# A change to a kernel

A Trainium2 kernel in raw Bass. Each change is traced through the code before it is run; then its result is given, and at the end why.

## The inputs

From the reference program:

~~~python
D_MODEL = 1024
BATCH = 1
SEQ = 256
DEPTH = 1
PLE_DIM = 256
SGU_CHUNK = 128
SGU_GROUPS = 8
SGU_WIDTH = D_MODEL
SGU_GROUP_DIM = SGU_WIDTH // SGU_GROUPS
ATT_HEADS = 16
HEAD_DIM = 64
ATT_WIDTH = ATT_HEADS * HEAD_DIM
MOBA_BLOCK = 256
MOBA_TOPK = 3
Q_CHUNK = 64
REL_BUCKETS = 32
REL_MAX_DIST = 1024
D_FF = 4 * D_MODEL
EPS = 1e-6
SPLITS = (SGU_WIDTH, SGU_WIDTH, ATT_WIDTH, ATT_WIDTH, ATT_WIDTH, D_MODEL, D_MODEL)
IN_COLS = sum(SPLITS)
_gather_blocks = jax.vmap(jax.vmap(lambda blocks, idx: blocks[idx]))
SSD_HEAD_DIM = 64
D_SSD = D_MODEL
SSD_HEADS = D_SSD // SSD_HEAD_DIM
SSD_GROUPS = 2
SSD_STATE = 128
CONV_K = 4
SSD_CHUNK = 128
CONV_CH = D_SSD + 2 * SSD_GROUPS * SSD_STATE
ATTN_HEAD_DIM = 64
D_ATTN = D_MODEL
ATTN_Q_HEADS = D_ATTN // ATTN_HEAD_DIM
ATTN_KV_HEADS = 2
Q_PER_KV = ATTN_Q_HEADS // ATTN_KV_HEADS
D_KV = ATTN_KV_HEADS * ATTN_HEAD_DIM
WINDOW = 128
ATTN_SCALE = ATTN_HEAD_DIM ** -0.5
D_MIX = D_SSD + D_ATTN
MOE_GROUPS = 8
TOP_K = 2
def setup_inputs(seed=0):
    out = dict(first_inputs(seed))
    for name, value in second_inputs(seed + 1).items():
        if name != "x":
            out[name + "_2"] = value
    return out
def setup_inputs(seed=0):
    import zlib
    import numpy as np
    out = dict(_drawn_inputs(seed))
    spreads = {}
    factors = {'ln_v_g': 3.988,
     'ln_v_b': 6.666,
     'norm_ple_g': 5.083,
     'conv_b_2': 2.727,
     'd_skip_2': 6.491,
     'ssd_norm_2': 3.778,
     'attn_sinks_2': 5.111,
     'attn_norm_2': 2.793,
     'norm_ffn_2': 4.178,
     'norm_final_2': 2.818}
    for name, (base, spread) in spreads.items():
        noise = np.random.default_rng([zlib.crc32(name.encode()), seed]).standard_normal(out[name].shape)
        drawn = base * np.exp(spread * noise) if base else spread * noise
        out[name] = __import__('jax').numpy.asarray(drawn.astype(out[name].dtype))
    for name, factor in factors.items():
        out[name] = (out[name] * factor).astype(out[name].dtype)
    return out
~~~

## The kernel

This version passes the check below. Parts that the changes do not touch are left out, as marked.

~~~python
from contextlib import ExitStack
import math
import numpy as np
import concourse.bass as bass
from concourse import mybir
F32 = mybir.dt.float32
F32R = mybir.dt.float32r
I32 = mybir.dt.int32
ALU = mybir.AluOpType
ACT = mybir.ActivationFunctionType
AX_X = mybir.AxisListType.X
P = 128
D = 1024
S = 256
MT = S // P
KT = D // P
HEADS, DH = 16, 64
# ... lines 18 to 24 left out
TAPS = 4
NE, EG = 64, 8
# ... lines 27 to 35 left out
Q_SCALE = DH ** -0.5
PANELS = ([("v", 0), ("v", 1), ("u", 0), ("u", 1), ("q", 0), ("q", 1), ("k", 0), ("k", 1),
# ... lines 38 to 42 left out
NP = len(PANELS)
AT = {panel: p for p, panel in enumerate(PANELS)}
# ... lines 45 to 60 left out
def program(nc, x_in, p_in, norm_mix_g, w_in, w_sgu, b_sgu, ln_v_g, ln_v_b, rel_bias, w_out, norm_ffn_g,
# ... lines 62 to 68 left out
    def panel_source(kind, j):
# ... lines 70 to 78 left out
        if kind in ("ff2", "wo2"):
            w, rows, half = {"ff2": w_ff2, "wo2": w_out_2}[kind], D * (j // 2), 512 * (j % 2)
# ... lines 81 to 87 left out
    with ExitStack() as ctx:
# ... lines 89 to 99 left out
        raw, w_split, h_both, _, heT, pick_r, pick_g, put, gates_seen, slots, hT = in_turn(
# ... lines 101 to 105 left out
        hid_hi, hid_lo, _, merged_lo, t_hi, t_lo, xeT, _, minus_ident, scales, h_e, y_lo, y_hi, areas = in_turn(
# ... lines 107 to 115 left out
        ident = sb("ident", [P, P])
# ... lines 117 to 124 left out
        stats = sb("stats", [P, 16])
# ... lines 126 to 135 left out
        def area(n, k=1):
            return areas[:, n:n + k, :].rearrange("p a n -> p (a n)")
        def rows_area(n):
            return area(n).rearrange("p (m c) -> p m c", m=MT)
        def cols_area(n, tiles=KT):
# ... lines 141 to 155 left out
        p_rows = area(8)[:, 1024:1536].rearrange("p (m c) -> p m c", m=MT)
        pT_hi, pT_lo = hid_hi[:, 0:2, :], hid_lo[:, 0:2, :]
        p_proj = rows_area(9)
        gate_rows = rows_area(5)
        q2T, xraw, xc, sz = (cols_area(0), area(1, 2)[:, 0:CT * (S + TAPS - 1)].rearrange("p (c t) -> p c t", c=CT),
                             area(3, 2)[:, 0:CT * S].rearrange("p (c t) -> p c t", c=CT), rows_area(5))
        scale_row = area(6)[:, 0:S]
        xtok, xdt, y, att = rows_area(6), rows_area(7), rows_area(8), rows_area(9)
        k2T = area(4)[:, 1024:1280]
# ... lines 165 to 170 stand in the diff
        cbm = sb("cbm_all", [P, 512])[:, :].rearrange("p (m g l) -> p m g l", m=MT, g=2)
        dts = dts_all[:, :].rearrange("p (n m h) -> p n m h", n=16, m=MT)
        t_all = rows_area(1)
        gains = rows_area(5)
        routerw = area(4)[:, 512:512 + KT * (EG + NE)].rearrange("p (k n) -> p k n", k=KT)
        pick = pick_r[:, :, :, :].bitcast(F32)
        diagonals = scales[:, 0:MT * P].rearrange("p (m c) -> p m c", m=MT)
        gate_of_slot = stats[:, 12:13]
        logits = area(3)[:, 0:144].rearrange("p (m e) -> p m e", m=MT)
# ... lines 180 to 193 left out
        banks = [four_banks[b // 4][:, b % 4, :] for b in range(8)]
# ... lines 195 to 200 left out
        w_rounded, w_ready = sem("w_rounded"), sem("w_ready")
# ... lines 202 to 207 left out
        squares, mean_ready, root_ready, rstd_ready = sem("squares"), sem("mean_ready"), sem("root_ready"), sem("rstd_ready")
        xn_a, xn_d, turned, hT_a, hT_d = sem("xn_by_scalar"), sem("xn_by_vector"), sem("turned"), sem("hT_by_scalar"), sem("hT_by_vector")
# ... lines 210 to 215 left out
        merged, x_ready, hid_squared, hid_rounded, hid_ready = (sem("merged"), sem("x_ready"), sem("hid_squared"),
# ... lines 217 to 221 left out
        x_turned, xtok_a, xtok_d, xdt_ready = sem("x_turned"), sem("xtok_by_scalar"), sem("xtok_by_vector"), sem("xdt_ready")
# ... lines 223 to 230 left out
        sums_stored, sums_spread, skipped = sem("sums_stored"), [sem(f"sums_spread_{m}") for m in range(MT)], sem("skipped")
        diag_made, diag_taken, xde_ready, state_made, state_ready, off_made = (sem("diag_made"), sem("diag_taken"), sem("xde_ready"),
                                                                               sem("state_made"), sem("state_ready"), sem("off_made"))
        y_gated = sem("y_gated")
        t_made, t_rounded, t_ready, routed, route_max, route_exp, marks_ready, ranks_made, marks_done = (
            sem("t_made"), sem("t_rounded"), sem("t_ready"), sem("routed"), sem("route_max"), sem("route_exp"), sem("marks_ready"), sem("ranks_made"), sem("marks_done"))
        pair_landed = {(w, half): sem(f"{w}_{half}_landed") for w in ("gate", "odd_gate", "up", "down")
# ... lines 238 to 242 left out
        left_made, half_projected, half_added = sem("left_made"), sem("half_projected"), sem("half_added")
# ... lines 244 to 249 left out
        downed, ye_a, ye_d, scattered = sem("downed"), sem("ye_by_scalar"), sem("ye_by_vector"), sem("scattered")
# ... lines 251 to 254 left out
        last_landed = {w: sem(f"last_quarter_of_{w}_landed") for w in ("up", "down")}
        def col(name, k):
            return cols[:, ROWS[name][0] + k:ROWS[name][0] + k + 1]
        def linker(eng, step):
            count = [0]
            def link(ins):
                count[0] += 1
                ins.then_inc(step, 1)
                eng.wait_ge(step, count[0])
# ... lines 264 to 290 left out
        def parts(p):
            k, n = shape(p)
            n += HEADS if PANELS[p][0] == "kv2" else 0
            return [w_split[:, 1 - p % 2, i, 0:k * n].rearrange("p (k n) -> p k n", k=k) for i in range(2)]
        def expert_panel(w, e, odd):
            s = {"up": 0, "down": 2, "gate": 4}[w] + e
            place = area(6 + 2 * e, 2) if w == "gate" and not odd else slots[:, s, :]
            return place.rearrange("p (k n) -> p k n", k=4 if w == "down" else 8)
        TURNS = [(xn, "norm_mix_g"), (None, None), (x, "norm_ffn_g"), (x, "norm_ple_g"),
                 (x, "norm_mix_2"), (att, "attn_norm"), (y, "ssd_norm"), (x, "norm_ffn_2")]
        T_MIX, T_MERGED, T_FFN, T_PLE, T_MIX2, T_ATT, T_SSD, T_FFN2 = range(8)
        def turns_before(t):
            return 4 * (t - (t > T_MERGED))
# ... lines 304 to 309 stand in the diff
        def turn_bank(t, b):
            if t in (T_FFN, T_MIX2):
                return banks[pair_of(AT["wo" if t == T_FFN else "pg", b // 2]) + b % 2]
            if t == T_PLE:
                return banks[2 - pair_of(AT["pg", 0]) + b % 2]
            if t == T_MIX:
                return banks[(5, 6, 7, 4)[b]]
            if t == T_ATT:
# ... lines 318 to 344 left out
        def _(sp):
            sp.dma_start(x[:, :, :], x_in[0].rearrange("(m p) c -> p m c", p=P)).then_inc(x_loaded, 16)
            for q in range(2 * NP):
                p, (kind, j) = q // 2, PANELS[q // 2]
                k = shape(p)[0] // 2
                if q >= RAW:
                    sp.wait_ge(w_ready, q - RAW + 1)
                rows, source = slice(k * (q % 2), k * (q % 2) + k), panel_source(kind, j)
                if kind == "q2":
                    for group in range(2):
                        sp.dma_start(loaded(q)[:, :, S * group:S * group + S], source[group][:, rows, :]).then_inc(landed[q % RAW], 16)
                elif loads(q) == 2:
                    for e in range(2):
                        sp.dma_start(loaded(q)[DH * e:DH * e + DH], source[e][:, rows, :]).then_inc(landed[q % RAW], 16)
                else:
                    sp.dma_start(loaded(q), source[:, rows, :]).then_inc(landed[q % RAW], 16)
                if q == 0:
                    load_rows(sp, ("norm_mix_2", "conv_w", "conv_b", "ssd_norm", "attn_norm", "norm_ffn_2"))
                if q == 1:
                    sp.dma_start(table[0:BUCKETS, :], rel_bias).then_inc(table_loaded, 16)
                    sp.dma_start(area(6)[0:BUCKETS + 1, 0:LINE], bucket_of_line).then_inc(table_loaded, 16)
                    sp.dma_start(w_s, w_sgu[0].rearrange("g t s -> t g s")).then_inc(ws_loaded, 16)
                if q == 3:
                    sp.dma_start(ln_vecs[:, 0, :], ln_v_g.to_broadcast([P, D])).then_inc(ln_loaded, 16)
                    sp.dma_start(ln_vecs[:, 1, :], ln_v_b.to_broadcast([P, D])).then_inc(ln_loaded, 16)
                    sp.dma_start(b_row.rearrange("p g t -> p (g t)"),
                                 b_sgu.rearrange("a g t -> a (g t)").to_broadcast([P, D])).then_inc(ln_loaded, 16)
                if q == 11:
                    for n, v in enumerate((dt_bias, a_log, d_skip, attn_sinks)):
                        sp.dma_start(heads4[:, n, :], v.to_broadcast([P, HEADS])).then_inc(heads_loaded, 16)
                    sp.dma_start(dtw[:, :, :], columns(w_in_2, 2560, HEADS)).then_inc(dtw_loaded, 16)
            def load(w, i, pair, odd, beyond, closing=False):
                weights, used = {"gate": (w_gate, gated), "up": (w_up, upped), "down": (w_down, downed)}[w]
                tokens = [None if beyond is None else tokens_of(pair, e) for e in range(2)]
# ... lines 379 to 404 stand in the diff
                def next_load(w, i):
                    load(w, first + i, i, i % 2, beyond)
                with sp.Fori(0, EARLY // 2) as j:
                    for n in (0, 1):
                        for w, ahead in (("gate", 2), ("up", 1), ("down", 1)):
                            load(w, 2 * j + n + ahead + first, 2 * j + n + ahead, (n + ahead) % 2, beyond)
                for i in (EARLY + 1, EARLY + 2):
                    next_load("up", i)
                    next_load("gate", i + 1)
                    next_load("down", i)
                next_load("up", EARLY + 3)
                next_load("down", EARLY + 3)
                for i in range(EARLY + 4, PAIRS - 1):
                    next_load("gate", i)
                    next_load("up", i)
                    next_load("down", i)
# ... lines 421 to 429 stand in the diff
            with sp.If(fullest > SLOTS):
                with sp.Fori(1, PASSES) as r:
                    for w in ("gate", "up", "down"):
                        load(w, r * PAIRS, 0, 0, r * SLOTS)
                    load("gate", r * PAIRS + 1, 1, 1, r * SLOTS)
                    rest_of_pass(r * PAIRS, r * SLOTS)
            for m in range(MT):
                sp.wait_ge(out_ready, m + 1)
                sp.dma_start(out[0, P * m:P * m + P, 512:], xn[:, m, 512:]).then_inc(out_stored, 16)
                if m == 0:
                    sp.wait_ge(out_by_scalar, 1)
                    sp.dma_start(out[0, 0:P, 0:512], xn[:, 0, 0:512]).then_inc(out_stored, 16)
            sp.wait_ge(out_stored, 32 * MT)
        @block.gpsimd
        def _(pool):
# ... lines 445 to 472 left out
            for half in range(2):
                at = slice(512 * half, 512 * half + 512)
                pool.wait_ge(x_ready, X_MLP + 2 * half + 2)
# ... lines 476 to 479 left out
            pool.wait_ge(turned, turns_before(T_MIX2) + 4)
            pool.wait_ge(rstd_ready, 5)
            for m in range(MT):
                nc.gpsimd.tensor_scalar(x[:, m, :], xg[:, m, :], stats[:, 8 + m:9 + m], 1.0, ALU.mult, ALU.mult).then_inc(x_ready, 1)
# ... lines 484 to 510 left out
            for m in range(MT):
                nc.gpsimd.tensor_tensor(y[:, m, :].rearrange("p (h d) -> p h d", h=HEADS), xtok[:, m, :].rearrange("p (h d) -> p h d", h=HEADS),
                                        heads4[:, 2, :].unsqueeze(2).to_broadcast([P, HEADS, DH]), ALU.mult).then_inc(skipped, 1)
            pool.wait_ge(y_gated, MT + 1)
            pool.dma_start(gains[:, 0, :], norm_ffn_2.to_broadcast([P, D])).then_inc(gains_loaded, 16)
            pool.dma_start(gains[:, 1, :], norm_final.rearrange("(a n) -> a n", a=1).to_broadcast([P, D])).then_inc(gains_loaded, 16)
            pool.dma_start(routerw[:, :, 0:EG], columns(w_router_group, 0, EG)).then_inc(router_loaded, 16)
            pool.dma_start(routerw[:, :, EG:], columns(w_router_expert, 0, NE)).then_inc(router_loaded, 16)
            nc.gpsimd.tensor_copy(above_b, above[:, :]).then_inc(flags_made, 1)
            nc.gpsimd.tensor_copy(ones_b, ones[:, :]).then_inc(flags_made, 1)
# ... lines 521 to 528 stand in the diff
                    nc.gpsimd.tensor_tensor(to, row, gain, ALU.mult).then_inc(t_made, 1)
        @block.scalar
        def _(act):
            link = linker(act, act_step)
            act_ = nc.scalar.activation
            def sum_squares(src, n, squared, first=0):
                for i in range(D // n):
                    part = slice(n * i, n * i + n)
                    last = act_(squared[:, 0, part], src[:, 0, part], ACT.Square,
                                accum_out=stats[:, first + i:first + i + 1])
# ... lines 539 to 542 left out
            def norm(t, n_stats):
                norms[0] += 1
                act.wait_ge(mean_ready, norms[0])
                act_(stats[:, 4:4 + n_stats], stats[:, 4:4 + n_stats], ACT.Sqrt).then_inc(root_ready, 1)
            def norm_x(ready, count, squared):
                load_roots()
                act.wait_ge(ready, count)
# ... lines 550 to 552 left out
            def turn(t, places=range(4)):
                _, gain = TURNS[t]
                for b in places:
                    act.wait_ge(turned, turns_before(t) + b + 1)
                    for k in (2 * b, 2 * b + 1):
                        psum = turn_bank(t, b)[:, S * (k % 2):S * (k % 2) + S]
                        last = act_((hT if t == T_FFN2 else h_hi)[:, k, :], psum, ACT.Copy, scale=col(gain, k) if gain else 1.0)
                    last.then_inc(hT_a, 1)
# ... lines 561 to 572 left out
            def empty(kind, j):
                p = AT[kind, j]
                act.wait_ge(panel_done, p + 1)
                for b, engine in enumerate(EMPTIED_BY[kind]):
# ... lines 577 to 580 left out
                    tiles = slice(4 * j + 2 * b, 4 * j + 2 * b + 2)
                    if kind == "v":
                        ins = act_(v_rows[:, b, half], bank[:, :], ACT.Gelu_apprx_tanh)
                    elif kind in ("ga", "gb"):
                        dst = {"ga": sgaT, "gb": sgbT}[kind][:, tiles, :]
                        ins = act_(dst.rearrange("p k t -> p (k t)"), bank[:, :], ACT.Tanh, scale=0.5)
                    elif kind == "pg":
                        ins = act_(gate_rows[:, b, half], bank[:, :], ACT.Sigmoid, scale=stats[:, 8 + b:9 + b])
                    elif kind == "z":
                        ins = act_(sz[:, b, half], bank[:, :], ACT.Silu if j else ACT.Copy, scale=mix_scale[:, b:b + 1])
                    elif kind == "q2":
                        ins = act_(q2T[:, 4 * j + 2 * b:4 * j + 2 * b + 2, :].rearrange("p k t -> p (k t)"), bank[:, :], ACT.Copy,
                                   scale=Q_SCALE)
                    elif kind == "va":
                        ins = act_(va[:, b, half], bank[:, :], ACT.Copy)
                    elif kind == "kv2":
                        act.wait_ge(row_ready, 1)
                        for m in range(MT):
                            at = (P + HEADS) * m
                            act_(dts[:, 15, m], bank[:, at + P:at + P + HEADS], ACT.Copy, scale=mix_scale[:, m:m + 1])
                            ins = act_(v2[:, m, :], bank[:, at:at + P], ACT.Copy, scale=mix_scale[:, m:m + 1])
                    elif kind == "xbc":
                        ins = act_(xraw[:, 4 * j + 2 * b:4 * j + 2 * b + 2, TAPS - 1:],
                                   bank[:, :].rearrange("p (c t) -> p c t", c=2), ACT.Copy)
                    ins.then_inc(emptied_a, 1)
# ... lines 606 to 626 left out
            def head_exp(n):
# ... lines 628 to 630 left out
                act_(soft[:, b, late], soft[:, b, late], ACT.Exp, bias=peak[:, n % 4, 0:1], scale=sign,
                     accum_out=head_sum[:, n % 4, 0:1])
                last = act_(soft[:, b, early], soft[:, b, early], ACT.Exp, bias=peak[:, n % 4, 1:2], scale=sign,
                            accum_out=head_sum[:, n % 4, 1:2])
# ... lines 635 to 666 left out
            for b in range(4):
# ... lines 668 to 670 left out
                source, hi, _ = halves_of_rows(q, b % 2)
# ... lines 672 to 754 left out
            act.wait_ge(x_ready, X_PLE)
# ... lines 756 to 760 left out
            act.wait_ge(mean_ready, norms[0])
# ... lines 762 to 767 left out
            act_(dts[:, 2], dts[:, 1], ACT.Exp, scale=-1.0).then_inc(dt_exp, 1)
# ... lines 769 to 801 left out
            for b in (1, 3):
                act.wait_ge(x_turned, b + 1)
                act_(xtok[:, b // 2, 512:1024], x_turn_bank(b)[:, :], ACT.Copy).then_inc(xtok_a, 1)
# ... lines 805 to 813 left out
            act.wait_ge(w_rounded, 2 * AT["wo2", 3] + 1)
            split(2 * AT["wo2", 3] + 1)
            act.wait_ge(heads_kept, 2 * HEADS)
            for half in range(2):
                last = act_(softT_flat[:, 0:512], att[:, 0, 512 * half:512 * half + 512], ACT.Square,
                            accum_out=stats[:, 2 * half:2 * half + 1])
# ... lines 820 to 824 left out
            for g in range(SSD_G):
                last = act_(state[:, 512 * g:512 * g + 512], banks[FIRST + g][:, :], ACT.Copy)
            last.then_inc(state_ready, 1)
            load_roots()
            norms[0] += 1
            act.wait_ge(mean_ready, norms[0])
            act_(stats[:, 4:6], stats[:, 4:6], ACT.Sqrt).then_inc(root_ready, 1)
            act.wait_ge(rstd_ready, norms[0])
# ... lines 833 to 839 stand in the diff
            turn(T_SSD, (2, 3))
            split(2 * AT["wo2", 1])
# ... lines 842 to 853 stand in the diff
            for m in range(MT):
                last = act_(diagonals[:, m, :], ident[:, :], ACT.Copy, scale=stats[:, 8 + m:9 + m])
            last.then_inc(t_rounded, 1)
            for m in range(MT):
                act.wait_ge(t_made, 3 + m)
                act_(t_hi[:, m, :], t_all[:, m, :], ACT.Copy, scale=stats[:, 8 + m:9 + m]).then_inc(t_rounded, 1)
            for n in range(2 * MT):
                act.wait_ge(left_made, n + 1)
                act_(t_lo[:, n // 2, 512 * (n % 2):512 * (n % 2) + 512], banks[LEFT[n]][:, :], ACT.Copy).then_inc(t_ready, 1)
# ... lines 863 to 865 left out
            def gather(couple, half, bank=0):
                act.wait_ge(gathered, 4 * couple + 2 * half + 1)
                act_(xeT[:, 4 * half:4 * half + 2].rearrange("p k o s -> p (k o s)"), banks[bank][:, :], ACT.Copy).then_inc(xe_a, 1)
            def experts(couple, odd, first=False, last=False):
# ... lines 870 to 878 left out
                act_(heT[:, :, :].rearrange("p c s -> p (c s)"), banks[2][:, :], ACT.Copy).then_inc(heT_ready, 1)
                act.wait_ge(put_turned, i + 1)
                if not first:
                    act.wait_ge(ye_d, i)
                act_(gates_seen[:, :], banks[3][:, 0:S], ACT.Copy, accum_out=gate_of_slot).then_inc(gate_kept, 1)
# ... lines 884 to 886 left out
                for half in range(2):
# ... lines 888 to 892 left out
                    act_(to, banks[half][:, :], ACT.Copy, scale=gate_of_slot).then_inc(ye_a, 1)
# ... lines 894 to 904 left out
            with act.If(fullest > SLOTS):
# ... lines 906 to 914 left out
                act.wait_ge(scattered, PAIRS * PASSES)
# ... lines 916 to 921 left out
            act.wait_ge(scattered, PAIRS)
            act_(area(6)[:, 1024:1536], banks[7][:, :], ACT.Square, accum_out=stats[:, 3:4]).then_inc(squares, 1)
            norm(None, MT)
            act.wait_ge(rstd_ready, norms[0])
            for m in range(MT):
                act.wait_ge(half_gained, m + 1)
                act_(xn[:, m, 0:512], xn[:, m, 0:512], ACT.Copy, scale=stats[:, 8 + m:9 + m]).then_inc(out_by_scalar, 1)
# ... lines 929 to 931 left out
        def _(pe):
            mm, turn_tile = nc.tensor.matmul, nc.tensor.transpose
# ... lines 934 to 937 left out
            def turn(t, places=range(4)):
                src, _ = TURNS[t]
                for b in places:
                    for k in (2 * b, 2 * b + 1):
                        for m in range(MT):
                            at = S * (k % 2) + P * m
                            last = turn_tile(turn_bank(t, b)[:, at:at + P], src[:, m, P * k:P * k + P], ident[:, :])
                    last.then_inc(turned, 1)
            def hT_ready(t, k=KT - 1):
                pe.wait_ge(hT_d, 4 * t + k // 2 + 1)
            def product(psum, a, a_at, b, b_at, start, stop, shared=False):
                for n, (i, j) in enumerate(((0, 0), (0, 1), (1, 0))):
                    last = mm(psum, a[i][a_at], b[j][b_at], start=(start and n == 0), stop=(stop and n == 2),
                              skip_group_check=shared)
                return last
            h = (h_hi, h_lo)
            every = slice(None)
# ... lines 955 to 1012 left out
            def score_pair(j):
                if j:
                    pe.wait_ge(scores_taken, 2 * j)
                rows = [slice(DH * e, DH * e + DH) for e in range(2)]
# ... lines 1017 to 1208 left out
            def score_pair_2(j):
                pe.wait_ge(scores_taken, HEADS + 2 * j)
                rows = [slice(DH * e, DH * e + DH) for e in range(2)]
# ... lines 1212 to 1232 left out
            def project_out(j, first, last_one, quarters=range(4), fresh=None):
                p = AT["wo2", j]
                for k in (k for c in quarters for k in (2 * c, 2 * c + 1)):
# ... lines 1236 to 1239 left out
                    for m in range(MT):
                        ins = product(banks[4 + 2 * m + j % 2][:, :], h, (every, k, slice(P * m, P * m + P)),
                                      parts(p), (every, k, every), first and k == 0, last_one and k == KT - 1)
                if quarters[-1] == 3:
                    ins.then_inc(panel_done, 1)
# ... lines 1245 to 1270 left out
            def diagonal(m):
                pe.wait_ge(xdt_ready, 1)
# ... lines 1273 to 1279 left out
                last.then_inc(diag_made, 1)
# ... lines 1281 to 1285 left out
            pe.wait_ge(xde_ready, 1)
# ... lines 1287 to 1298 left out
            def project_state(j, group, fresh=None):
                p = AT["wo2", j]
                pe.wait_ge(w_ready, 2 * p + group + 1)
                for k in range(4 * group, 4 * group + 4):
                    if fresh is not None and k % 2 == 0:
                        hT_ready(fresh, k)
                    for m in range(MT):
                        ins = product(banks[4 + 2 * m + group][:, :], h, (every, k, slice(P * m, P * m + P)),
                                      parts(p), (every, k, every), k % 4 == 0, k % 4 == 3)
                ins.then_inc(half_projected, 1)
            pe.wait_ge(y_gated, 2)
            turn(T_SSD, (0, 1))
            pe.wait_ge(y_gated, 3)
            turn(T_SSD, (2, 3))
            pe.wait_ge(att_added, 2)
            project_state(0, 0, T_SSD)
            pe.wait_ge(att_added, 4)
            project_state(0, 1, T_SSD)
            pe.wait_ge(half_added, 2)
# ... lines 1318 to 1336 stand in the diff
                return last
            keep_rows(0, 1)
            pe.wait_ge(flags_made, 3)
            pe.wait_ge(t_rounded, 1)
            for m in range(MT):
                pe.wait_ge(t_made, 3 + m)
                for half in range(2):
                    part, bank = slice(512 * half, 512 * half + 512), banks[LEFT[2 * m + half]]
# ... lines 1345 to 1351 left out
                    mm(bank[:, :], minus_ident[:, :], t_hi[:, m, part], start=False, stop=True).then_inc(left_made, 1)
# ... lines 1353 to 1358 left out
            mm(ranks[:, 2 * NE:3 * NE], ones_b, marks[:, 1, :], start=False, stop=True).then_inc(ranks_made, 1)
# ... lines 1360 to 1369 left out
            def scatter_half(half, m, closing=False):
                for y in (y_hi, y_lo):
                    last = mm(banks[4 + 2 * m + half][:, :], put[:, m, :], y[:, 512 * half:512 * half + 512],
                              start=False, stop=closing and y is y_lo, skip_group_check=reopened[0])
                return last
# ... lines 1375 to 1385 stand in the diff
                for m in range(MT):
                    last = scatter_half(0, m, True)
                last.then_inc(half_scattered, 1)
                pe.wait_ge(ye_a, 4 * final + 4)
                scatter_whole(1, 0).then_inc(row_scattered, 1)
                scatter_whole(1, 1).then_inc(scattered, 1)
            def experts(couple, odd, first_one=False, last_one=False):
                i = 2 * couple + odd
                pe.wait_ge(xe_a, 2 * couple + 2)
                pe.wait_ge(xe_d, 2 * couple + 2)
# ... lines 1396 to 1405 stand in the diff
                        elif k % 4 == 0:
                            pe.wait_ge(pair_landed[w, k // 4], 32 * (i + 1))
                        if k == 6 and w == "up" and odd and last_one:
                            pe.wait_ge(last_landed[w], 2 * (couple + 1))
                        for e in range(2):
                            last = mm(bank[SLOTS * e:SLOTS * e + SLOTS, :], xeT[:, k, odd, SLOTS * e:SLOTS * e + SLOTS],
                                      expert_panel(w, e, odd)[:, k, :], start=(k == 0), stop=(k == KT - 1))
                        if k % 4 == 3:
                            last.then_inc(done, 1)
                if not first_one and not (odd and last_one):
                    pe.wait_ge(ye_a, 2 * i)
                    pe.wait_ge(ye_d, i)
                if odd and not last_one:
                    pe.wait_ge(picked, couple + 2)
# ... lines 1420 to 1425 stand in the diff
                last.then_inc(he_turned, 1)
                pe.wait_ge(picked_g, couple + 1)
                for m in range(MT):
                    last = turn_tile(banks[3][:, P * m:P * m + P], pick_g[:, m, 2 * odd:2 * odd + 2, :].rearrange("p e s -> p (e s)"),
                                     ident[:, :])
                last.then_inc(put_turned, 1)
                if odd and not last_one:
# ... lines 1433 to 1440 stand in the diff
                    pe.wait_ge(xe_d, 2 * couple + 4)
                pe.wait_ge(pair_landed["down", 0], 32 * (i + 1))
                def down(c, half):
                    for e in range(2):
                        last = mm(banks[half][SLOTS * e:SLOTS * e + SLOTS, :], heT[:, c, SLOTS * e:SLOTS * e + SLOTS],
                                  expert_panel("down", e, odd)[:, c, 512 * half:512 * half + 512],
# ... lines 1447 to 1451 left out
                down(1, 1).then_inc(downed, 1)
                pe.wait_ge(pair_landed["down", 1], 32 * (i + 1))
                if odd and last_one:
                    for half in range(2):
                        down(2, half)
                    pe.wait_ge(last_landed["down"], 2 * (couple + 1))
                    down(3, 0).then_inc(half_downed, PAIRS // 2)
                    down(3, 1).then_inc(downed, 1)
                else:
# ... lines 1461 to 1463 left out
                    down(3, 1).then_inc(downed, 1)
# ... lines 1465 to 1494 left out
        def _(dve):
            link = linker(dve, dve_step)
            tt, ts, stt = nc.vector.tensor_tensor, nc.vector.tensor_scalar, nc.vector.scalar_tensor_tensor
# ... lines 1498 to 1505 left out
            def rstd(n_stats, width, in_halves=False, between=()):
# ... lines 1507 to 1510 left out
                ts(stats[:, 4:4 + n_stats], stats[:, 0:n_stats], 1.0 / width, EPS, ALU.mult, ALU.add).then_inc(mean_ready, 1)
# ... lines 1512 to 1515 left out
            def turn(t, places=range(4)):
                _, gain = TURNS[t]
                for b in places:
                    if t == T_FFN2:
                        dve.wait_ge(turned, turns_before(t) + b + 1)
                    else:
                        dve.wait_ge(hT_a, 4 * t + b + 1)
                    for k in (2 * b, 2 * b + 1):
                        psum = turn_bank(t, b)[:, S * (k % 2):S * (k % 2) + S]
                        if t == T_FFN2:
                            last = ts(hT[:, k, :], psum, col(gain, k), None, ALU.mult)
                        elif gain:
                            last = stt(h_lo[:, k, :], psum, col(gain, k), h_hi[:, k, :], ALU.mult, ALU.subtract)
                        else:
                            last = tt(h_lo[:, k, :], psum, h_hi[:, k, :], ALU.subtract)
                    last.then_inc(hT_d, 1)
# ... lines 1532 to 1555 left out
            def empty(kind, j):
                p = AT[kind, j]
                dve.wait_ge(panel_done, p + 1)
                for b, engine in enumerate(EMPTIED_BY[kind]):
# ... lines 1560 to 1563 left out
                    if kind == "q2":
                        ins = ts(q2T[:, 4 * j + 2 * b:4 * j + 2 * b + 2, :].rearrange("p k t -> p (k t)"), bank[:, :], Q_SCALE, None,
                                 ALU.mult)
                    elif kind == "va":
                        ins = copy(va[:, b, half], bank[:, :])
                    elif kind == "wo":
                        ins = tt(x[:, b, half], bank[:, :], x[:, b, half], ALU.add)
                    elif kind == "kv2":
                        ins = tt(k2T, bank[:, 0:S], scale_row, ALU.mult)
                    elif kind == "xbc":
                        ins = tt(xraw[:, 4 * j + 2 * b:4 * j + 2 * b + 2, TAPS - 1:],
# ... lines 1575 to 1577 left out
            def add_high(kind, j):
                before = emptied("a", AT[kind, j] - 1)
                for b in range(2):
# ... lines 1581 to 1583 left out
                    if kind == "q":
                        ins = stt(to, high, Q_SCALE, to, ALU.mult, ALU.add)
                    else:
                        ins = tt(to, high, to, ALU.add)
# ... lines 1588 to 1617 left out
            def gate_mixed(half):
                dve.wait_ge(emptied_a, emptied("a", AT["ga", half]))
                dve.wait_ge(ya_ready, 4)
                tiles = slice(4 * half, 4 * half + 4)
                flat = lambda v: v[:, tiles, :].rearrange("p k t -> p (k t)")
                link(stt(flat(uT), flat(sgaT), 1.0, flat(uT), ALU.add, ALU.mult))
            def merge(first, last_one):
                dve.wait_ge(heads_kept, 2 * last_one)
                tiles = slice(first, last_one)
                tt(sgbT[:, tiles, :], sgbT[:, tiles, :], uT[:, tiles, :], ALU.add).then_inc(merged, 1)
            def split_merged(first, last_one, groups):
                dve.wait_ge(hT_a, 4 * T_MERGED + last_one // 2)
                tiles = slice(first, last_one)
# ... lines 1631 to 1686 left out
            for i in range(4):
                dve.wait_ge(sgu_mixed, i + 1)
                mixed, tiles = area(9)[:, 512 * i:512 * i + 512], slice(2 * i, 2 * i + 2)
# ... lines 1690 to 1877 left out
            last.then_inc(xdt_ready, 1)
# ... lines 1879 to 1882 left out
            dve.wait_ge(xdt_ready, 1)
            tt(by_head(xde), by_head(xdt[:, 0, :]), spread(dts[:, 9, 0]), ALU.mult).then_inc(xde_ready, 1)
# ... lines 1885 to 1890 left out
            def add_diagonal(m, half):
                dve.wait_ge(diag_made, m + 1)
                dve.wait_ge(skipped, m + 1)
                part = y[:, m, 512 * half:512 * half + 512]
                tt(part, banks[SECOND + half][:, :], part, ALU.add).then_inc(diag_taken, 1)
            def gate(m, *halves):
# ... lines 1897 to 1901 left out
            def add_state(j, group):
                dve.wait_ge(half_projected, 2 * j + group + 1)
                if group:
                    dve.wait_ge(half_added, 2 * j + 2)
                for m in range(MT):
                    part = x[:, m, 512 * j:512 * j + 512]
                    stt(part, banks[4 + 2 * m + group][:, :], stats[:, 8 + 2 * m + group:9 + 2 * m + group], part, ALU.mult, ALU.add)\
                        .then_inc(x_ready if group else half_added, 1)
            def add_att(half):
                dve.wait_ge(x_ready, X_OUT1)
                dve.wait_ge(panel_done, AT["wo2", 2 + half] + 1)
                for m in range(MT):
                    part = x[:, m, 512 * half:512 * half + 512]
                    stt(part, banks[4 + 2 * m + half][:, :], att_scale[:, m:m + 1], part, ALU.mult, ALU.add).then_inc(att_added, 1)
# ... lines 1916 to 1932 left out
            ts(stats[:, 4:6], stats[:, 0:2], 1.0 / D, EPS, ALU.mult, ALU.add).then_inc(mean_ready, 1)
# ... lines 1934 to 1943 left out
            dve.wait_ge(skipped, 2)
# ... lines 1945 to 1950 left out
            gate(0, 0, 1)
            add_att(0)
            for half in range(2):
                add_diagonal(1, half)
                gate(1, half)
# ... lines 1956 to 1962 stand in the diff
            add_att(1)
            split(2 * AT["wo2", 0] + 1)
            turn(T_SSD, (2, 3))
            split(2 * AT["wo2", 1])
            dve.wait_ge(root_ready, norms[0])
            recip(stats[:, 8:12], stats[:, 4:8]).then_inc(rstd_ready, 1)
            dve.wait_ge(rstd_ready, norms[0])
            add_state(0, 0)
            split(2 * AT["wo2", 1] + 1)
# ... lines 1972 to 1979 stand in the diff
            for m in range(MT):
                last = ts(logits[:, m, :], banks[m][:, 0:72], stats[:, 8 + m:9 + m], None, ALU.mult)
            last.then_inc(logits_kept, 1)
            dve.wait_ge(logits_kept, 1)
            experts_only = slice(1, 9)
            scores = logits.rearrange("p m (g e) -> p m g e", e=EG)
            rows = lambda v: v.rearrange("p m g e -> p (m g) e")
            row = lambda v: v.rearrange("p m g -> p (m g)")
            every = [P, MT * 9, EG]
# ... lines 1989 to 2043 left out
            def experts(couple, at_pair, odd, first=False, last=False):
# ... lines 2045 to 2056 left out
                if not first:
                    dve.wait_ge(scattered, i)
# ... lines 2059 to 2134 left out
~~~

## The check

Each version is built for the chip and then run in the instruction-level simulator with its race detector on. The run must end, and the outputs must be finite and agree with the reference within bounds. A version can fail by a data race, a semaphore race, a deadlock, NaN or inf, wrong values, a read of memory that it has not written, or a refusal by the build. The simulator fills memory that was never written with NaN and refuses most reads of bytes that still belong to an earlier tile. The race detector takes semaphore waits and drains, with what follows from them, as order. Queue order serves between TensorE's matmuls and transposes, except in the row-tile case below; on another engine it does not order a compute instruction's write after an earlier compute instruction's read, whatever the distance. It also counts as data races, when nothing orders them, two engines on one PSUM bank and 32-partition quadrant, reads included; two matmuls from different row tiles of one tiling mode into one bank and quadrant; and two Pool instructions in which different Q7 cores both read or both write the same 16 partitions, the cores being counted from each operand's start partition. A wait on an engine's compute instruction covers its earlier compute instructions. Most reads of SBUF or PSUM bytes last written under another tensor's name are refused, padding included.

## Change 1, to the kernel above

~~~diff
--- before.py
+++ after.py
@@ -165,6 +165,7 @@
         v2 = area(4)[:, 1536:1792].rearrange("p (m c) -> p m c", m=MT)
         b_tok = area(4)[:, 1792:2048].rearrange("p (g n) -> p g n", g=2)
         decay = [area(1 - m).rearrange("p (h l) -> p h l", h=HEADS) for m in range(MT)]
+        squared = area(1).rearrange("p (n c) -> p n c", n=2 * MT)
         sums_rows = area(8)[0:HEADS, 0:S]
         state = area(2)[:, 0:1024]
         xde = area(2)[:, 1024:2048]
@@ -304,6 +305,7 @@
         LEFT = (2, 0, 1, 2)
         BESIDE_2 = (("xbc", 1), ("xbc", 2), ("z", 0), ("z", 1))
         FIRST, SECOND = pair_of(AT["z", 0]), pair_of(AT["z", 1])
+        ATT_NORM = 6
         X_MLP, X_PLE, X_OUT1, X_MIX2, X_MOE = 4, 8, 10, 14, 18
         SPLIT_BESIDE = ((0, 1), (2,), (3,), (4,), (5,), (6,), (7,), (8,))
         SPLIT_AT = (0, 1, 4, 5, 8, 9, 12, 13)
@@ -379,26 +381,22 @@
                 rows = 2 if w == "down" else 4
                 for piece in range(3 if closing else 2):
                     half = min(piece, 1)
-                    if not isinstance(i, int) or (w == "gate" and i > 1) or (w != "gate" and i > 0):
+                    if not isinstance(i, int) or i > 0:
                         sp.wait_ge(used, 2 * i - (3 if w == "gate" else 1) + half)
                     part = slice(rows * half, rows * half + rows)
                     if closing and half:
                         part = slice(rows * (piece + 1) // 2, rows * (piece + 2) // 2)
                     landed_now = last_landed[w] if piece == 2 else pair_landed["odd_gate" if w == "gate" and odd else w, half]
                     for e in range(2):
-                        if isinstance(i, int) and (w, i) == ("gate", 0):
-                            sp.wait_ge(turned, turns_before(T_SSD) + 4)
-                            sp.wait_ge(mean_ready, 7)
-                        elif isinstance(i, int) and (w, i, e) == ("up", 0, 0):
-                            sp.wait_ge(w_ready, 2 * NP)
-                        elif isinstance(i, int) and (w, i, e) in (("up", 0, 1), ("down", 0, 0)):
-                            sp.wait_ge(half_projected, 2)
-                        elif isinstance(i, int) and (w, i) in (("down", 0), ("gate", 1)):
-                            sp.wait_ge(half_projected, 4)
                         cond = {} if beyond is None else {"cond": tokens[e] > beyond}
                         sp.dma_start(expert_panel(w, e, odd)[:, part, :],
                                      weights[0, 2 * pair + e].rearrange("(p k) n -> p k n", p=P)[:, part, :],
                                      **cond).then_inc(landed_now, 16)
+            def first_load(w, odd, e, half):
+                rows = 2 if w == "down" else 4
+                part = slice(rows * half, rows * half + rows)
+                sp.dma_start(expert_panel(w, e, odd)[:, part, :], {"gate": w_gate, "up": w_up, "down": w_down}[w][0, 2 * odd + e]
+                             .rearrange("(p k) n -> p k n", p=P)[:, part, :]).then_inc(pair_landed["odd_gate" if odd else w, half], 16)
             def tokens_of(pair, e):
                 return sp.value_load(count_i[0:1, bass.ds(2 * pair + e, 1)], min_val=0, max_val=S)
             def rest_of_pass(first, beyond):
@@ -421,9 +419,37 @@
                 next_load("gate", PAIRS - 1)
                 for w in ("up", "down"):
                     load(w, first + PAIRS - 1, PAIRS - 1, 1, beyond, closing=True)
-            for w in ("gate", "up", "down"):
-                load(w, 0, 0, 0, None)
-            load("gate", 1, 1, 1, None)
+            sp.wait_ge(xdt_ready, 1)
+            sp.wait_ge(skipped, MT)
+            first_load("gate", 0, 0, 0)
+            sp.wait_ge(turned, turns_before(T_ATT) + 4)
+            sp.wait_ge(mean_ready, ATT_NORM)
+            first_load("gate", 0, 1, 1)
+            sp.wait_ge(xde_ready, 1)
+            sp.wait_ge(diag_made, MT)
+            first_load("gate", 0, 0, 1)
+            sp.wait_ge(turned, turns_before(T_SSD) + 4)
+            sp.wait_ge(mean_ready, ATT_NORM + 1)
+            first_load("gate", 0, 1, 0)
+            sp.wait_ge(w_ready, 2 * NP - 2)
+            first_load("up", 0, 0, 1)
+            sp.wait_ge(half_projected, 1)
+            first_load("up", 0, 1, 1)
+            sp.wait_ge(w_ready, 2 * NP - 1)
+            first_load("up", 0, 1, 0)
+            sp.wait_ge(w_ready, 2 * NP)
+            first_load("up", 0, 0, 0)
+            sp.wait_ge(half_projected, 2)
+            first_load("down", 0, 0, 0)
+            first_load("down", 0, 1, 0)
+            first_load("down", 0, 0, 1)
+            sp.wait_ge(half_projected, 3)
+            first_load("down", 0, 1, 1)
+            first_load("gate", 1, 0, 1)
+            sp.wait_ge(half_projected, 4 + MT - 1)
+            first_load("gate", 1, 0, 0)
+            first_load("gate", 1, 1, 0)
+            first_load("gate", 1, 1, 1)
             sp.wait_ge(marks_done, 1)
             fullest = sp.value_load(count_i[0:1, NE:NE + 1], min_val=0, max_val=S)
             rest_of_pass(0, 0)
@@ -521,8 +547,8 @@
             nc.gpsimd.tensor_scalar(minus_ident[:, :], ident[:, :], -1.0, 1.0, ALU.mult, ALU.mult).then_inc(flags_made, 1)
             pool.wait_ge(gains_loaded, 32)
             for half in range(2):
-                pool.wait_ge(x_ready, X_OUT1 + 2 * half + 2)
                 for m in range(MT):
+                    pool.wait_ge(x_ready, X_OUT1 + 2 * half + m + 1)
                     to, row, gain = (v.rearrange(order, k=KT)[:, :, 64 * half:64 * half + 64]
                                      for v, order in ((t_all[:, m, :], "t (k p) -> t k p"), (x[:, m, :], "t (p k) -> t k p"),
                                                       (gains[:, 0, :], "t (p k) -> t k p")))
@@ -833,7 +859,7 @@
             for m, g in ((0, 0), (0, 1), (1, 0)):
                 act.wait_ge(y_gated, m + 1)
                 part = slice(512 * g, 512 * g + 512)
-                last = act_(xtok[:, m, part], y[:, m, part], ACT.Square, accum_out=stats[:, 2 * m + g:2 * m + g + 1])
+                last = act_(squared[:, 2 * m + g, :], y[:, m, part], ACT.Square, accum_out=stats[:, 2 * m + g:2 * m + g + 1])
             last.then_inc(squares, 1)
             turn(T_SSD, (0, 1))
             split(2 * AT["wo2", 0] + 1)
@@ -842,12 +868,16 @@
             norm(T_SSD, 4)
             split(2 * AT["wo2", 1] + 1)
             load_roots()
-            for half in range(2):
-                turn(T_FFN2, (2 * half + 1,))
-                for m in range(MT):
-                    part = slice(512 * half, 512 * half + 512)
-                    last = act_(rows_area(2)[:, m, part], x[:, m, part], ACT.Square,
-                                accum_out=stats[:, 2 * half + m:2 * half + m + 1])
+            turn(T_FFN2, (1,))
+            for m in range(MT):
+                act_(rows_area(2)[:, m, 0:512], x[:, m, 0:512], ACT.Square, accum_out=stats[:, m:m + 1])
+            _, ffn_gain = TURNS[T_FFN2]
+            for m in range(MT):
+                act.wait_ge(turned, turns_before(T_FFN2) + 3 + m)
+                for k in (6, 7):
+                    last = act_(hT[:, k, P * m:P * m + P], banks[3][:, S * (k - 6):S * (k - 6) + P], ACT.Copy, scale=col(ffn_gain, k))
+                last.then_inc(hT_a, 1)
+                last = act_(rows_area(2)[:, m, 512:], x[:, m, 512:], ACT.Square, accum_out=stats[:, 2 + m:3 + m])
             last.then_inc(squares, 1)
             norm(T_FFN2, MT)
             act.wait_ge(rstd_ready, norms[0])
@@ -1318,19 +1348,35 @@
             project_state(1, 0)
             pe.wait_ge(x_ready, X_OUT1 + 2)
             turn(T_FFN2, (0, 1))
-            project_state(1, 1)
+            def turn_rows(m):
+                pe.wait_ge(x_ready, X_OUT1 + 3 + m)
+                if m:
+                    pe.wait_ge(hT_d, 4 * T_FFN2 + 2)
+                    pe.wait_ge(hT_a, 4 * T_FFN2 + 2)
+                for k in range(4, KT):
+                    last = turn_tile(banks[k // 2][:, S * (k % 2):S * (k % 2) + P], x[:, m, P * k:P * k + P], ident[:, :])
+                last.then_inc(turned, 1)
+            last_panel = AT["wo2", 1]
+            pe.wait_ge(w_ready, 2 * last_panel + 2)
+            for m in range(MT):
+                for k in range(4, KT):
+                    if (m, k) == (1, 6):
+                        turn_rows(0)
+                    ins = product(banks[5 + 2 * m][:, :], h, (every, k, slice(P * m, P * m + P)),
+                                  parts(last_panel), (every, k, every), k == 4, k == KT - 1)
+                ins.then_inc(half_projected, 1)
             pe.wait_ge(router_loaded, 32)
-            def route(half):
-                pe.wait_ge(hT_d, 4 * T_FFN2 + half + 1)
-                pe.wait_ge(hT_a, 4 * T_FFN2 + half + 1)
-                for m in range(MT):
-                    for k in range(4 * half, 4 * half + 4):
-                        last = mm(banks[m][:, 0:72], hT[:, k, P * m:P * m + P], routerw[:, k, :], start=(k == 0), stop=(k == KT - 1))
+            def route(m, half, ready):
+                pe.wait_ge(hT_d, 4 * T_FFN2 + ready)
+                pe.wait_ge(hT_a, 4 * T_FFN2 + ready)
+                for k in range(4 * half, 4 * half + 4):
+                    last = mm(banks[m][:, 0:72], hT[:, k, P * m:P * m + P], routerw[:, k, :], start=(k == 0), stop=(k == KT - 1))
                 return last
-            route(0)
-            pe.wait_ge(x_ready, X_MIX2)
-            turn(T_FFN2, (2, 3))
-            route(1).then_inc(routed, 1)
+            route(0, 0, 1)
+            route(1, 0, 1)
+            turn_rows(1)
+            route(0, 1, 2)
+            route(1, 1, 3).then_inc(routed, 1)
             def keep_rows(*places):
                 for b in places:
                     last = mm(banks[4 + b][:, :], ident[:, :], x[:, b // 2, 512 * (b % 2):512 * (b % 2) + 512], start=True, stop=False)
@@ -1375,11 +1421,12 @@
             def scatter_whole(half, m):
                 return mm(banks[4 + 2 * m + half][:, :], put[:, m, :].bitcast(F32), h_e[:, :],
                           start=False, stop=True, skip_group_check=reopened[0])
-            def scatter():
-                for m in range(MT):
+            def scatter(tiles=range(MT)):
+                for m in tiles:
                     for half in range(2):
                         last = scatter_half(half, m)
-                last.then_inc(scattered, 1)
+                if tiles[-1] == MT - 1:
+                    last.then_inc(scattered, 1)
             def last_scatter(final):
                 pe.wait_ge(put_ready, 2 * final + 2)
                 pe.wait_ge(ye_d, 2 * final + 2)
@@ -1396,10 +1443,6 @@
                 for w, bank, done in (("gate", banks[2], gated), ("up", banks[3], upped)):
                     if w == "up" and not first_one:
                         pe.wait_ge(put_ready, i)
-                    if w == "up" and odd and last_one:
-                        pe.wait_ge(ye_a, 2 * i)
-                        pe.wait_ge(ye_d, i)
-                        scatter()
                     for k in range(KT):
                         if k % 4 == 0 and w == "gate":
                             pe.wait_ge(pair_landed["odd_gate" if odd else w, k // 4], 32 * (couple + 1))
@@ -1420,6 +1463,10 @@
                     gather(couple + 1, 0)
                 if not odd and not first_one:
                     scatter()
+                if odd and last_one:
+                    pe.wait_ge(ye_a, 2 * i)
+                    pe.wait_ge(ye_d, i)
+                    scatter((0,))
                 pe.wait_ge(he_ready, i + 1)
                 for c in range(4):
                     last = turn_tile(banks[2][:, P * c:P * c + P], h_e[:, :].rearrange("s (p c) -> s c p", c=4)[:, c, :], ident[:, :])
@@ -1433,8 +1480,8 @@
                     pe.wait_ge(xe_a, 2 * couple + 3)
                     pe.wait_ge(xe_d, 2 * couple + 3)
                     gather(couple + 1, 1)
-                if odd and not last_one:
-                    scatter()
+                if odd:
+                    scatter((1,) if last_one else range(MT))
                 pe.wait_ge(heT_ready, i + 1)
                 if odd and not last_one:
                     pe.wait_ge(xe_a, 2 * couple + 4)
@@ -1956,7 +2003,7 @@
             turn(T_SSD, (0, 1))
             dve.wait_ge(y_gated, 3)
             part = y[:, 1, 512:]
-            link(nc.vector.tensor_tensor_reduce(xtok[:, 1, 512:], part, part, 1.0, 0.0, ALU.mult, ALU.add, stats[:, 3:4]))
+            link(nc.vector.tensor_tensor_reduce(squared[:, 3, :], part, part, 1.0, 0.0, ALU.mult, ALU.add, stats[:, 3:4]))
             norms[0] += 1
             dve.wait_ge(squares, norms[0])
             ts(stats[:, 4:8], stats[:, 0:4], 2.0 / D, EPS, ALU.mult, ALU.add).then_inc(mean_ready, 1)
@@ -1972,8 +2019,16 @@
             add_state(0, 1)
             turn(T_FFN2, (0,))
             add_state(1, 0)
-            add_state(1, 1)
-            turn(T_FFN2, (2,))
+            _, ffn_gain = TURNS[T_FFN2]
+            for m in range(MT):
+                dve.wait_ge(half_projected, 4 + m)
+                dve.wait_ge(half_added, 3 + m)
+                part = x[:, m, 512:]
+                stt(part, banks[5 + 2 * m][:, :], stats[:, 9 + 2 * m:10 + 2 * m], part, ALU.mult, ALU.add).then_inc(x_ready, 1)
+                dve.wait_ge(turned, turns_before(T_FFN2) + 3 + m)
+                for k in (4, 5):
+                    last = ts(hT[:, k, P * m:P * m + P], banks[2][:, S * (k - 4):S * (k - 4) + P], col(ffn_gain, k), None, ALU.mult)
+                last.then_inc(hT_d, 1)
             rstd(MT, D, in_halves=True)
             dve.wait_ge(consts_made, 1)
             dve.wait_ge(routed, 1)
~~~

### Trace

1. Hunks in order.
 - `squared = area(1)` seen as 4×512. `ATT_NORM = 6`.
 - `load`: the special first-pair waits go, and `first_load` is added.
 - SP: 16 first DMAs behind waits, some sharing one, into areas 6–9 and `slots`.
 - Pool: the `x_ready` wait becomes one per row.
 - ACT: squares of `y` go to `squared`; T_FFN2 turns for k=6,7 are done per row.
 - PE: the last `wo2` panel is split by row, with `turn_rows` and a per-row `route`.
 - PE: `scatter(tiles)` is split for the last pair.
 - DVE: fourth square to `squared`; last state addition and hT k=4,5 per row.

2. `squared`: 4·512 = 2048 columns, one area. Area 1 is also `decay[0]` (`area(1 - m)`, m=0) and `t_all`. Could ACT overwrite decay that PE still reads? ACT's first square waits `y_gated` 1. `gate(0, 0, 1)` follows `add_diagonal`, which waits `diag_made` 1, so diagonal 0 is finished. Could Pool write `t_all` over a late square? Pool waits `x_ready` 11, which comes from `add_state(0, 1)`. DVE reaches that after `root_ready`, hence after `mean_ready` and `squares`; its own fourth square is linked. Both ends hold.

3. Even gate panels. `area(6 + 2 * e, 2)` is 4096 columns; half 0 is the first area, half 1 the second.
 - e0 h0 = area 6 = xtok: `xdt_ready` 1 and `skipped` 2 cover the printed readers, and the four squares that once wrote here have moved.
 - e1 h1 = area 9 = att: turned 4·(5−1)+4 = 20, plus `mean_ready` 6.
 - e0 h1 = area 7 = xdt: `xde_ready` 1 and `diag_made` 2.
 - e1 h0 = area 8 = y: turned 24 and `mean_ready` 7.
 Is 6 the attention norm? The removed code used 7 for the SSD norm, Pool uses `rstd_ready` 5 for the T_MIX2 norm, and DVE prints the attention `mean_ready` line before the SSD one. The number fits. Some area users are in lines left out.

4. `slots` against raw, `w_split` and h. The `in_turn` layout is left out. Sizes: a slot is 4096 floats, a half 2048, the same as half a panel. The old waits put up e1 and down e0 behind `half_projected` 2, so panel `wo2` 0 lies there. Taking consecutive halves with the first three over raw: up e1 h1 = hi k0–3 of `wo2` 0 (wait 1); down e0 h0, e0 h1, e1 h0 = hi k4–7, lo k0–3, lo k4–7 (wait 2); down e1 h1 = hi k0–3 of `wo2` 1 (wait 3); odd gate e0 h0 = hi k4–7 (wait 5), e0 h1 = lo k0–3 (wait 3), e1 h0 = lo k4–7 (wait 5); e1 h1 = the start of h (wait 5). Every wait equals the last read of its bytes. For raw, `w_ready` 2NP−2, 2NP−1 and 2NP fit a ring of three. The layout is an inference, but nothing printed opposes it.

5. `half_projected`: project_state gives 1, 2, 3; the new loop gives 4 and 5. SP waits `4 + MT - 1` = 5, DVE waits 4+m. `add_state(1, 0)` gives `half_added` 3 and 4, and DVE waits 3+m.

6. Does the PE/DVE/ACT ring close on itself? PE: m=0 k4–7 into bank 5, hp 4; m=1 k4,5 into bank 7; `turn_rows(0)` waits `x_ready` 13. DVE takes hp 4, adds, posts 13, then waits turned 27. PE turns into banks 2 and 3, posts 27, finishes k6,7, hp 5. DVE copies k4,5 (hT_d 30), takes hp 5, posts 14, waits 28. PE's `turn_rows(1)` waits 14, hT_d 30, hT_a 30. ACT: place 1 gives 29, row 0 gives 30 after turned 27. No cycle.

7. `turn_rows(1)` reuses the same columns of banks 2 and 3 as row 0. DVE reads bank 2 and ACT bank 3; hT_d 30 and hT_a 30 cover both reads, so neither PE overwriting nor a bank conflict appears. Earlier users of banks 2 and 3 (SSD turns, diagonals) are behind the `y_gated` waits and `hT_ready(fresh, k)`. The Trainium skill's PSUM page calls two engines on one bank and quadrant a collision; here they are separated.

8. hT may share bytes with h. Row 0 writes hT[:, 4:8, 0:128] while PE still runs m=1, k=6,7, reading h columns 128–255. If hT lies exactly over h_lo, those bytes are disjoint, and PE has completed every m=0 product before 27. Row 1 columns are written only after 28, behind all products. hT[:, 0:4] is written after `project_state(1, 0)`, as before.

9. `route`: (0,0) and (1,0) need 29 on both counters, (0,1) needs 30, (1,1) needs 31. Banks 0 and 1 start at k=0, stop at k=7; the bank 2/3 turns between do not touch their bits. `keep_rows` rewrites banks 4 and 5 after `x_ready` 14, so DVE's reads are done.

10. ACT squares: x halves are covered by turned 26 for columns 0–511 and 27+m for the rest. stats 0–3 each get one sum, as before; the SSD read of stats 0–3 precedes `mean_ready` 7, which `norm(T_SSD, 4)` waits for.

11. Pool: half 0 waits 11, 12; half 1 waits 13, 14. Its view covers x columns 64·8·half up to 512 more, exactly the half posted. `t_made` order is unchanged.

12. `load`: integer gate calls start at i=2, wait 2·2−3 = 1. The integer gate 1 call is gone; later passes carry register indices. Each `pair_landed` gets 2×16 = 32 from `first_load`, as PE expects. SP's new waits depend on nothing SP issues later.

13. Last pair scatter. `put_ready` i precedes the up loop; ye_a 2i and ye_d i precede `scatter((0,))`. `scatter((1,))` posts `scattered` i at the place where other odd pairs post it. DVE's `scattered, i` wait guards put. Could `he_ready` need that post first? Other odd pairs already have `he_ready` before it; a last-only branch, if any, is left out.

14. Nothing found fails. The riskiest new access is the early slot and hT writing beside the last panel's products, closed by hp 3 and 5 and by the row split. Unseen layout and scratch users keep some doubt; the forecast is that the version should pass.

Verdict before the run: it passes the check (chance of passing: 85 in 100).

### Result

The version passed the check. It also gave the right result on a Trainium2 chip.

## Why change 1 passed

A near version failed with a data race:

~~~text
PsumBankConflict: PSUM bank conflict (core 0): Activation READ(banks0) and the earlier DVE READ(banks0) both use PSUM bank 2, partitions 0-31, and nothing orders them: the earlier instruction is DVE instruction #633 and engine Activation is only synchronized with DVE instructions through #631.
[cut]
~~~

From that version to this one:

~~~diff
--- before.py
+++ after.py
@@ -876,5 +876,5 @@
                 act.wait_ge(turned, turns_before(T_FFN2) + 3 + m)
                 for k in (6, 7):
-                    last = act_(hT[:, k, P * m:P * m + P], banks[2 + m][:, P * (k - 4):P * (k - 4) + P], ACT.Copy, scale=col(ffn_gain, k))
+                    last = act_(hT[:, k, P * m:P * m + P], banks[3][:, S * (k - 6):S * (k - 6) + P], ACT.Copy, scale=col(ffn_gain, k))
                 last.then_inc(hT_a, 1)
                 last = act_(rows_area(2)[:, m, 512:], x[:, m, 512:], ACT.Square, accum_out=stats[:, 2 + m:3 + m])
@@ -1351,6 +1351,9 @@
             def turn_rows(m):
                 pe.wait_ge(x_ready, X_OUT1 + 3 + m)
+                if m:
+                    pe.wait_ge(hT_d, 4 * T_FFN2 + 2)
+                    pe.wait_ge(hT_a, 4 * T_FFN2 + 2)
                 for k in range(4, KT):
-                    last = turn_tile(banks[2 + m][:, P * (k - 4):P * (k - 4) + P], x[:, m, P * k:P * k + P], ident[:, :])
+                    last = turn_tile(banks[k // 2][:, S * (k % 2):S * (k % 2) + P], x[:, m, P * k:P * k + P], ident[:, :])
                 last.then_inc(turned, 1)
             last_panel = AT["wo2", 1]
@@ -2025,5 +2028,5 @@
                 dve.wait_ge(turned, turns_before(T_FFN2) + 3 + m)
                 for k in (4, 5):
-                    last = ts(hT[:, k, P * m:P * m + P], banks[2 + m][:, P * (k - 4):P * (k - 4) + P], col(ffn_gain, k), None, ALU.mult)
+                    last = ts(hT[:, k, P * m:P * m + P], banks[2][:, S * (k - 4):S * (k - 4) + P], col(ffn_gain, k), None, ALU.mult)
                 last.then_inc(hT_d, 1)
             rstd(MT, D, in_halves=True)
~~~

The riskiest place is the row-wise turn of `x` for T_FFN2. After `turned` reaches 27+m, DVE copies k=4,5 and ACT copies k=6,7, with no wait between the two engines. They must therefore never share a PSUM bank.

`turn_rows` now writes `banks[k // 2]`, so k=4,5 land in bank 2, which only DVE reads, and k=6,7 in bank 3, which only ACT reads. Both rows use the same columns, so PE could overwrite row 0 before ACT has read it; DVE's row 0 copies already come before its post of `x_ready` 14, for which PE waits. For m=1, `pe.wait_ge(hT_d, 4 * T_FFN2 + 2)` and the matching `hT_a` wait, both 30, close that.

The near version used `banks[2 + m]`. For row 0 all four tiles sat in bank 2: DVE read columns 0–255 and ACT 256–511. Its message reports an Activation READ and a DVE READ of bank 2 with nothing ordering them; the pair is likely these `act_` and `ts` copies, DVE being #633. Disjoint columns do not help. The deciding rule, in the message and in the PSUM skill page, is that two engines on one bank and quadrant collide, reads included; the page measured this on trn2. The new bank choice without the two PE waits was not run.

The trace in hindsight. The forecast was right. Step 7 decided it: "DVE reads bank 2 and ACT bank 3" is what the near version lacked. The waits for 30 belong to the new layout, in which both rows use the same banks; the near version gave each row its own. Step 6 gave the order that makes it free of a cycle. Step 4 is false in "Every wait equals the last read of its bytes": in its own layout lo k0–3 of `wo2` 0 is last read at `half_projected` 1, while SP waits for 2, which is stricter. Step 4's layout and step 8's overlay of hT on h_lo were guesses about left-out lines. Step 12's first integer gate index 2 is unsupported: after the `Fori` the printed index is `EARLY + 2` and that value is not shown. The pass shows no fault from the early loads in that run.

To carry over. When a PSUM turn is split by row and two engines empty it under one semaphore, check that each engine has its own bank, not merely its own columns, and, where both rows use the same banks, that the next row's write waits for both readers.
